# A change to a kernel

A Trainium2 kernel in raw Bass. Each change is traced through the code before it is run; then its result is given, and at the end why.

## The inputs

From the reference program:

~~~python
D_MODEL = 1024
BATCH = 1
SEQ = 256
DEPTH = 2
N_A = DEPTH // 2
N_B = DEPTH - N_A
N_META = 16
POOL_WINDOWS = (2, 4, 8, 16)
N_POOL_GROUPS = len(POOL_WINDOWS)
POOL_GROUP_DIM = D_MODEL // N_POOL_GROUPS
MAX_WINDOW = max(POOL_WINDOWS)
N_HEADS = 8
QK_NOPE_DIM = 128
QK_ROPE_DIM = 64
V_HEAD_DIM = 128
Q_LORA_RANK = 384
KV_LORA_RANK = 256
ROPE_THETA = 10000.0
ATTN_SCALE = (QK_NOPE_DIM + QK_ROPE_DIM) ** -0.5
Q_BLOCK = 128
N_EXPERT_GROUPS = 4
EXPERTS_PER_GROUP = 8
N_EXPERTS = N_EXPERT_GROUPS * EXPERTS_PER_GROUP
TOP_K_IN_GROUP = 2
D_EXPERT = 256
MOE_GROUP_ROWS = 256
RMS_EPS = 1e-6
NEG_INF = -1e30
D_FF = 2816
NORM_EPS = 1e-6
NSA_HEADS = 8
NSA_KV_HEADS = 2
NSA_GROUP = NSA_HEADS // NSA_KV_HEADS
NSA_HEAD_DIM = 64
CMP_BLOCK = 32
CMP_STRIDE = 16
SEL_BLOCK = 64
SEL_TOPK = 16
WINDOW = 512
FORCE_SCORE = 1e4
SSD_HEADS = 16
SSD_HEAD_DIM = 64
SSD_D_INNER = SSD_HEADS * SSD_HEAD_DIM
SSD_GROUPS = 2
SSD_STATE = 128
SSD_CONV = 4
SSD_CHUNK = 128
SSD_NORM_EPS = 1e-5
def setup_inputs(seed=0):
    out = dict(first_inputs(seed))
    for name, value in second_inputs(seed + 1).items():
        if name != "x":
            out[name + "_2"] = value
    return out
def setup_inputs(seed=0):
    import zlib
    import numpy as np
    out = dict(_drawn_inputs(seed))
    spreads = {}
    factors = {'b_q_norm': 3.362,
     'router_g_bias': 3.202,
     'a_cmp_pe_k_2': 191.128,
     'a_cmp_pe_v_2': 8.0,
     'c_w1_2': 8.0,
     'c_w2_2': 8.0,
     'c_ln_b_2': 5.739,
     'c_k_k_2': 7.438}
    for name, (base, spread) in spreads.items():
        noise = np.random.default_rng([zlib.crc32(name.encode()), seed]).standard_normal(out[name].shape)
        drawn = base * np.exp(spread * noise) if base else spread * noise
        out[name] = __import__('jax').numpy.asarray(drawn.astype(out[name].dtype))
    for name, factor in factors.items():
        out[name] = (out[name] * factor).astype(out[name].dtype)
    return out
~~~

## The kernel

This version passes the check below. Parts that the changes do not touch are left out, as marked.

~~~python
import math
from contextlib import ExitStack
import numpy as np
# ... lines 4 to 9 stand in the diff
P = 128
D = 1024
KT = D // P
SEQ = 256
N_META = 16
L1 = SEQ + N_META
Q_TILES_1 = [(0, 128), (128, 128), (256, 16)]
NEG = -1e30
EPS = [1e-6, 1e-5, 64e-5, 4e-6]
POOL_G = 4
POOL_WINDOWS = (2, 4, 8, 16)
HEADS = 8
NOPE = 128
ROPE = 64
# ... lines 24 to 27 left out
N_GROUPS = 4
PER_GROUP = 8
N_EXP = N_GROUPS * PER_GROUP
TURNS = N_EXP // 4
D_EXP = 256
CAP = 32
# ... lines 34 to 37 left out
HD = 64
CMP_BLOCK = 32
CMP_STRIDE = 16
N_CMP = (SEQ - CMP_BLOCK) // CMP_STRIDE + 1
SSD_HEADS = 16
SSD_GROUPS = 2
# ... lines 44 to 50 left out
RC = 32
# ... lines 52 to 57 left out
C_ID, C_ONE, C_CAUSAL, C_TRI, C_ROT, C_HEAD = 0, 128, 256, 384, 512, 640
C_COS, C_SIN = 768, 768 + L1
C_CMPM = C_SIN + L1
# ... lines 61 to 68 stand in the diff
def constants():
    c = np.zeros((P, C_END), np.float32)
# ... lines 71 to 88 left out
    tc = np.arange(RC)
    c[:, C_RWK:C_RWK + RC] = (p[:, None] % RC) < tc[None, :]
# ... lines 91 to 98 stand in the diff
def pool_counts():
    t = np.arange(L1)
# ... lines 101 to 103 left out
UNIT = 2048
# ... lines 105 to 136 left out
def pack_ffn(gate, up, down):
    g, u = (np.asarray(w).reshape(KT, P, FF_T, P).transpose(2, 1, 0, 3).reshape(FF_T, P, KT * P) for w in (gate, up))
    gu = np.concatenate([g, u], axis=2)
# ... lines 140 to 142 left out
def pack_experts(gate, up, down):
    g, u = (np.asarray(w).reshape(TURNS, 4, KT, P, D_EXP).transpose(0, 2, 3, 1, 4) for w in (gate, up))
# ... lines 145 to 154 stand in the diff
    first = [np.concatenate([i[f"a_cmp_w1_{kind}_2"][0].reshape(CMP_BLOCK, HD, HD).transpose(1, 0, 2).reshape(HD, -1)] * 2) for kind in "kv"]
    rows = [np.concatenate([i[f"a_cmp_pe_{kind}_2"][0].T] * 2) for kind in "kv"]
    second = [np.concatenate([i[f"a_cmp_w2_{kind}_2"][0]] * 2) for kind in "kv"]
    return np.concatenate([w.reshape(-1) for w in first]), np.concatenate(rows + second, axis=1).reshape(-1)
# ... lines 159 to 165 stand in the diff
    MOE_ORDER += _next[0:4] + [("dn", 4 * _i + n) for n in range(4)] + _next[4:]
def unit_order():
# ... lines 168 to 212 left out
    for layer in range(2):
# ... lines 214 to 237 left out
        self.sem = nc.alloc_semaphore(name)
# ... lines 239 to 242 left out
    def at(self, n):
        return self.sem, self.base + n
    def one(self):
        self.given += 1
        return self.sem, 1
# ... lines 248 to 257 left out
        self.units, at = [], {}
# ... lines 259 to 272 left out
        self.slot, self.before, self.turn = [], [], []
        used, turns = [s - SLOTS for s in range(SLOTS)], [0] * (SLOTS + EXTRA)
        for u, (name, _, _, _) in enumerate(self.units):
# ... lines 276 to 284 left out
    def take(self, name, i=0):
        assert self.units[self.taken][:2] == (name, i), (self.units[self.taken], name, i)
        self.taken += 1
        return self.taken - 1
# ... lines 289 to 292 left out
    def buf(self, u):
        _, _, rows, n = self.units[u]
        if self.slot[u] < SLOTS:
            return self.W[0:rows, self.slot[u], 0:n]
        return self.extra[0:rows, self.slot[u] - SLOTS, 0:n]
# ... lines 298 to 313 left out
        self.xn = nc.alloc_sbuf_tensor("xn", [P, KT, L1], F32)
        self.sq = nc.alloc_sbuf_tensor("sq", [P, KT, L1], F32)
        self.rs = nc.alloc_sbuf_tensor("rs", [P, 2, L1], F32)
        self.cst = nc.alloc_sbuf_tensor("cst", [P, C_END], F32)
        self.vec = nc.alloc_sbuf_tensor("vec", [P, VEC_ROWS], F32)
        self.stream = Stream(nc, ins)
        self.ps = nc.alloc_psum_tensor("ps", [P, 8, 512], F32)
        self.small = nc.alloc_sbuf_tensor("small", [P, 8], F32)
        self.eps = nc.alloc_sbuf_tensor("eps", [P, len(EPS)], F32)
        self.dve_step, self.act_step = Signal(nc, "dve_step"), Signal(nc, "act_step")
    def sig(self, name):
        if name not in self.signals:
            self.signals[name] = self.spare.pop() if self.spare else Signal(self.nc, name)
        return self.signals[name].begin()
# ... lines 328 to 333 left out
    def fullest(self, engine, count):
        return engine.value_load(count[0:1, 0:1], min_val=0, max_val=L1)
    def con(self, at, n=P):
        return self.cst[:, at:at + n]
    def col(self, name, i=0, n=1):
        at = VEC_AT[name] + i
        return self.vec[:, at:at + n]
# ... lines 341 to 343 left out
def rms_norm(K, src, dst, gain, eps=1e-6, add_to=None, factor=1.0):
# ... lines 345 to 347 left out
    squared_a, squared_v = K.sig("squared"), K.sig("squared_v")
    summed, rooted, scaled, inverse = K.sig("summed"), K.sig("rooted"), K.sig("scaled"), K.sig("inverse")
# ... lines 350 to 383 left out
        self.name, self.x, self.store, self.T, self.token_tiles, self.by, self.after, self.onto = name, x, store, T, tiles, by, after, onto
# ... lines 385 to 393 left out
        self.K, self.group = K, group
        self.loads = [(g, b) for g in group for b in range(len(g.loads))]
    def run(self, before={}, banks=8):
        K, nc, S = self.K, self.K.nc, self.K.stream
        made = K.sig("lin_made")
# ... lines 399 to 439 left out
            def take(eng, by):
                for n, (i, (at, cw, tile)) in enumerate(tiles):
                    g, b = self.loads[i]
                    if g.by != by:
                        continue
                    if g.onto is not None:
                        eng.wait_ge(*done[id(g.onto)])
                    eng.wait_ge(*made.at(n + 1))
                    c = g.loads[b][0]
                    if g.token_tiles:
                        last = g.store(tile, c, cw, K.ps[0:g.token_tiles[tile][1], n % banks, 0:cw])
                    else:
                        last = g.store((c + at) // P, K.ps[0:cw, n % banks, 0:g.T])
                    last.then_inc(*stored[by].one())
# ... lines 454 to 462 left out
    nc, I = K.nc, K.ins
# ... lines 464 to 476 left out
def pool_mixer(K):
    nc, I = K.nc, K.ins
    gt = KT // POOL_G
    with ExitStack() as ctx:
        pad = max(POOL_WINDOWS)
        run = ctx.enter_context(nc.sbuf_tensor("run", [P, 2, KT, pad + L1], F32))
        S = K.stream
# ... lines 484 to 487 left out
        made, stored = K.sig("tile_made"), K.sig("tile_stored")
# ... lines 489 to 517 left out
        def _(pe):
            pe.wait_ge(*S.arrived(w_unit))
            for g in range(POOL_G):
                pe.wait_ge(*pooled.at(g + 1))
                for m in range(gt):
# ... lines 523 to 525 left out
                    mm.then_inc(*made.one())
def first_of(dve, K, mask, score, top):
    nc, n = K.nc, mask.shape[2]
    iota = K.con(C_IOTA + 8 - n, n).rearrange("p (a n) -> p a n", a=1).to_broadcast([P, 3, n])
# ... lines 530 to 547 stand in the diff
            u = S.take(f"moe_{what}_{layer}", j)
            if what == "gu":
                gu[j] = u
                S.free(u, gu_done.at(j + 1))
# ... lines 552 to 559 stand in the diff
            S.advance(sp)
        @block.tensor
# ... lines 562 to 568 stand in the diff
        @block.scalar
# ... lines 570 to 651 stand in the diff
        do(v.reduce_max(S(8, 9), G, AX))
# ... lines 653 to 666 stand in the diff
        do(v.scalar_tensor_tensor(out=S(24, 32), in0=S(40, 48), scalar=NEG, in1=S(24, 32), op0=ALU.mult, op1=ALU.add))
        do(v.reduce_max(S(11, 12), S(24, 32), AX))
        v.tensor_tensor(S(56, 57), S(11, 12), S(10, 11), ALU.subtract).then_inc(*ex.one())
# ... lines 670 to 711 stand in the diff
    hidT = sb("slot_hidT", [P, 2, ET, P])
    yt = sb("slot_y", [P, 2, D])
    s = lambda name: Signal(nc, f"slot_{name}_{layer}")
    sel_made, gated_made, x_made, xg_a, xg_v = s("sel"), s("gated"), s("x_made"), s("xg_a"), s("xg_v")
# ... lines 716 to 725 stand in the diff
                    pe.wait_ge(xg_v.sem, i)
# ... lines 727 to 735 stand in the diff
            pe.wait_ge(xg_v.sem, min(i + 2, TURNS))
# ... lines 737 to 739 left out
        def gate_up(i, ks):
            for k in ks:
                pe.wait_ge(*S.arrived(gu[KT * i + k]))
# ... lines 743 to 747 left out
                mm.then_inc(gu_done.sem, 1)
        def turn_hidden(i):
            pe.wait_ge(hid_made.sem, i + 1)
            pe.wait_ge(xg_a.sem, min(i + 2, TURNS))
            for m in range(ET):
                mm = nc.tensor.transpose(K.ps[:, 2, m * P:(m + 1) * P], hid[:, i % 2, m * P:(m + 1) * P], K.con(C_ID))
# ... lines 754 to 762 stand in the diff
                    for j in range(4):
                        R = slice(j * CAP, (j + 1) * CAP)
# ... lines 765 to 780 stand in the diff
            gate_up(i, (0, 1))
# ... lines 782 to 796 left out
            if i:
# ... lines 798 to 842 stand in the diff
                v.tensor_tensor(hid[:, (i - 1) % 2], sil[:, (i - 1) % 2], K.ps[:, (i - 1) % 2, D_EXP:2 * D_EXP], ALU.mult).then_inc(hid_made.sem, 1)
                dve.wait_ge(hid_turned.sem, i)
                v.tensor_copy(hidT[:, (i - 1) % 2], K.ps[:, 2, 0:ET * P].rearrange("p (m c) -> p m c", m=ET)).then_inc(hidT_made.sem, 1)
# ... lines 846 to 865 stand in the diff
    silu_made, gated = sg("silu_made"), sg("gated")
    gate_up_ready = lambda i, j: (gu_made.sem, 3 * i + j + 1) if j < 3 else gu_done.at(KT * (i + 1))
# ... lines 868 to 873 stand in the diff
        pe.wait_ge(copied.sem, 1)
        def gate_up(i, j):
            e = 4 * i + j
            if e:
                pe.wait_ge(hid_made.sem, ET * e)
# ... lines 879 to 891 left out
        for n, (i, half, j, m) in enumerate(downs):
# ... lines 893 to 898 left out
            for k in range(ET):
# ... lines 900 to 903 left out
                if n % 16 == 15:
                    mm.then_inc(dn_done.sem, 1)
            if n % 16 < 15:
                mm.then_inc(d_made.sem, 1)
    def scalar(act):
        for e in range(N_EXP):
            act.wait_ge(*gate_up_ready(*divmod(e, 4)))
            for m in range(ET):
# ... lines 912 to 918 stand in the diff
            for m in range(ET):
                dve.wait_ge(silu_made.sem, ET * e + m + 1)
                nc.vector.tensor_tensor(sil[:, e % 2, m], sil[:, e % 2, m], K.ps[:, 7, 0:L1], ALU.mult).then_inc(gated.sem, 1)
                dve.wait_ge(gated.sem, ET * e + m + 1)
                nc.vector.tensor_tensor(hid[:, e % 4, m], sil[:, e % 2, m], K.ps[:, 2 + m, 0:L1], ALU.mult).then_inc(hid_made.sem, 1)
        for n, (i, half, j, m) in enumerate(downs):
# ... lines 925 to 953 left out
def mla_heads(K, oT):
    nc, S = K.nc, K.stream
# ... lines 956 to 961 left out
    with ExitStack() as ctx:
        def sb(name, shape):
            return ctx.enter_context(nc.sbuf_tensor(name, shape, F32))
# ... lines 965 to 968 left out
        turn, latr = sb("mla_turn", [P, L1]), sb("lat_root", [P, 2, L1])
# ... lines 970 to 972 left out
        rs = K.rs[:, 1]
# ... lines 974 to 976 left out
        hk_made, hq_made, sq_made, summed, rooted = K.sig("hk_made"), K.sig("hq_made"), K.sig("squared"), K.sig("summed"), K.sig("rooted")
# ... lines 978 to 981 left out
        s_made, s_ready, e_made, p_ready = K.sig("s_made"), K.sig("s_ready"), K.sig("e_made"), K.sig("p_ready")
# ... lines 983 to 1168 left out
        def _(dve):
# ... lines 1170 to 1213 left out
            for u in range(n + 3):
                if u < n:
# ... lines 1216 to 1218 left out
                    ps, to = K.ps[:, u % 2], Sc[:, u % 3]
# ... lines 1220 to 1252 left out
def final_norm(K):
    nc = K.nc
    rms_norm(K, K.h[:], K.xn[:], K.col("final_norm", 0, KT))
    with nc.Block() as block:
# ... lines 1257 to 1263 stand in the diff
        self.made, self.squared, self.inverse = K.sig("out_made"), K.sig("out_rooted"), K.sig("out_inverse")
        self.scaled_v, self.scaled_a, self.turned = K.sig("out_scaled_v"), K.sig("out_scaled_a"), K.sig("out_turned")
# ... lines 1266 to 1270 left out
    def tensor(self, pe):
        nc, K = self.K.nc, self.K
        for t in range(2):
            pe.wait_ge(*self.scaled_v.at(t + 1))
            pe.wait_ge(*self.scaled_a.at(t + 1))
            for k in range(KT):
                mm = nc.tensor.transpose(K.ps[:, k // 2, k % 2 * SEQ + t * P:k % 2 * SEQ + (t + 1) * P], self.y[:, t, k * P:(k + 1) * P], K.con(C_ID))
                if t == 1 and k % 2 == 1:
                    mm.then_inc(*self.turned.one())
    def scalar(self, act):
        nc, K = self.K.nc, self.K
        eps = EPS.index(self.grow * 1e-6)
        for t in range(2):
            act.wait_ge(*self.made.at(t + 1))
            link(act, K.act_step, nc.scalar.activation(self.junk[:, t].rearrange("p (b n) -> p b n", b=2), self.bank(t), ACT.Square, accum_out=self.ss[:, 0, t:t + 1]))
            nc.scalar.activation(self.ss[:, 1, t:t + 1], self.ss[:, 0, t:t + 1], ACT.Sqrt, bias=K.eps[:, eps:eps + 1],
                                 scale=self.grow / D).then_inc(*self.squared.one())
            act.wait_ge(*self.inverse.at(t + 1))
            nc.scalar.activation(self.y[:, t, 512:], self.bank(t)[:, 1], ACT.Copy, scale=self.ss[:, 2, t:t + 1]).then_inc(*self.scaled_a.one())
    def vector(self, dve):
        nc, K = self.K.nc, self.K
        for t in range(2):
            dve.wait_ge(*self.squared.at(t + 1))
            nc.vector.reciprocal(self.ss[:, 2, t:t + 1], self.ss[:, 1, t:t + 1]).then_inc(*self.inverse.one())
            dve.wait_ge(*self.inverse.at(t + 1))
            nc.vector.tensor_scalar(self.y[:, t, 0:512], self.bank(t)[:, 0], self.ss[:, 2, t:t + 1], None, ALU.mult).then_inc(*self.scaled_v.one())
        for k in range(KT):
            dve.wait_ge(*self.turned.at(k // 2 + 1))
            nc.vector.scalar_tensor_tensor(out=K.h[:, k, 0:SEQ], in0=K.ps[:, k // 2, k % 2 * SEQ:(k % 2 + 1) * SEQ], scalar=self.gain[:, k:k + 1],
                                           in1=K.h[:, k, 0:SEQ], op0=ALU.mult, op1=ALU.add)
def ffn(K, name, g_in, g_out):
    nc, S = K.nc, K.stream
# ... lines 1303 to 1305 left out
    with ExitStack() as ctx:
        def sb(label, shape, dt=F32):
            return ctx.enter_context(nc.sbuf_tensor(f"{label}_{K.next()}", shape, dt))
        high, low = sb("ffn_wh", [P, parts, UNIT], F32R), sb("ffn_wl", [P, parts, UNIT], F32R)
# ... lines 1310 to 1312 left out
        sil, hid = sb("ffn_sil", [P, 2, SEQ]), sb("ffn_hid", [P, 2, SEQ])
        sq = K.sq[:, :, 0:SEQ]
        rs = K.rs[:, 1, 0:SEQ]
        x_high, x_split, squared, summed = K.sig("x_high"), K.sig("x_split"), K.sig("squared"), K.sig("squares_added")
        totalled, rooted = K.sig("summed"), K.sig("rooted")
# ... lines 1318 to 1322 left out
        last = len(FF_ORDER) - 1
# ... lines 1324 to 1450 left out
def nsa_ssd(K, gain, post_gain):
    nc = K.nc
    X = K.xn[:, :, 0:SEQ]
    xk = lambda k: X[:, k]
    xt = lambda k, t0, tn: X[:, k, t0:t0 + tn]
    with ExitStack() as outer:
        joined = outer.enter_context(nc.sbuf_tensor("joined", [P, 2, 512 + SSD_INNER], F32))
        with ExitStack() as ctx:
            def sb(name, shape):
                return ctx.enter_context(nc.sbuf_tensor(name, shape, F32))
# ... lines 1461 to 1464 left out
            with ExitStack() as inner:
                qkv = inner.enter_context(nc.sbuf_tensor("qkv", [P, 8, SEQ], F32))
                xbc = inner.enter_context(nc.sbuf_tensor("xbc", [P, XBC // P, SEQ], F32))
# ... lines 1468 to 1473 left out
        def turn(m):
            for j in range(2):
                for t in range(2):
                    at = (2 * m + j) * P
                    mm = nc.tensor.transpose(K.ps[:, m % 4, (2 * j + t) * P:(2 * j + t + 1) * P], joined[:, t, at:at + P], K.con(C_ID))
            return mm
        project_joined(K, turn, lambda feat, m: feat[:, 2 * m:2 * m + 2], (512 + SSD_INNER) // P, "ab_out", post_gain)
def branches(K, X, qkv, tv, xbc, z, cv, rows, dta, acs, joined):
    nc, S = K.nc, K.stream
    scale = HD ** -0.5
# ... lines 1484 to 1488 left out
    half = CMP_STRIDE
# ... lines 1490 to 1496 left out
        def sb(name, shape):
            return ctx.enter_context(nc.sbuf_tensor(name, shape, F32))
# ... lines 1499 to 1508 left out
        misc, first = S.take("cmp_misc"), [S.take("cmp_w1", j) for j in range(2)]
# ... lines 1510 to 1519 left out
        gated, conv_done = K.sig("gated"), K.sig("pooled")
        s_made, s_ready, e_made = K.sig("s_made"), K.sig("s_ready"), K.sig("e_made")
# ... lines 1522 to 1798 left out
    nc, S = K.nc, K.stream
    with ExitStack() as ctx:
        feat = ctx.enter_context(nc.sbuf_tensor(f"feat_{K.next()}", [P, n, SEQ], F32))
        made, taken, unit_done = K.sig("tile_made"), K.sig("tile_stored"), K.sig("unit_done")
# ... lines 1803 to 1848 left out
        def sb(name, shape):
            return ctx.enter_context(nc.sbuf_tensor(name, shape, F32))
# ... lines 1851 to 1855 left out
        ms = sb("ssd_ms", [P, 2, SSD_GROUPS, 2])
        made, taken = K.sig("tile_made"), K.sig("tile_stored")
# ... lines 1858 to 1905 left out
        made, s_ready, e_made, ready = K.sig("s_made"), K.sig("s_ready"), K.sig("e_made"), K.sig("p_ready")
# ... lines 1907 to 1991 left out
        def sb(name, shape):
            return ctx.enter_context(nc.sbuf_tensor(name, shape, F32))
# ... lines 1994 to 2019 left out
        def turn(m):
            at = K.ps[:, m % 4].rearrange("p (a q s t) -> p a s q t", a=2, q=4, s=2)
            for s in range(2):
                for a in range(2):
                    mm = nc.tensor.transpose(at[:, a, s], y[:, 2 * m + s, a * P:(a + 1) * P], K.con(C_ID))
            return mm
# ... lines 2026 to 2030 left out
        def sb(name, shape):
            return ctx.enter_context(nc.sbuf_tensor(name, shape, F32))
# ... lines 2033 to 2054 left out
        def vector(dve):
            nc.vector.tensor_tensor(xx[:, :, 1:], X[:, :, 0:SEQ - 1], X[:, :, 1:], ALU.subtract)
            link(dve, K.dve_step, nc.vector.tensor_scalar(xx[:, :, 0:1], X[:, :, 0:1], -1.0, None, ALU.mult))
            for i in MIX_ORDER:
                for kt in range(KT):
                    last = nc.vector.scalar_tensor_tensor(out=mix[i][:, kt], in0=xx[:, kt], scalar=K.col("c_mu_2", 8 * i + kt),
                                                          in1=X[:, kt], op0=ALU.mult, op1=ALU.add)
                last.then_inc(*mix_made.one())
        project.run(before={"vector": vector})
def rwkv_factors(K, mix_v, v, r, k, sg, a, kk, ar, cl):
    nc, S = K.nc, K.stream
# ... lines 2066 to 2070 left out
        kk_in, squared, summed, rooted = K.sig("s_ready"), K.sig("squared"), K.sig("summed"), K.sig("rooted")
# ... lines 2072 to 2116 left out
            def take(c):
                return nc.scalar.copy(v[:, c], K.ps[:, 4 + c % 4, 0:QW])
# ... lines 2119 to 2179 left out
    made, masked = K.sig("tile_made"), K.sig("tile_stored")
# ... lines 2181 to 2243 left out
        made, taken = K.sig("tile_made"), K.sig("tile_stored")
# ... lines 2245 to 2297 left out
        S, Sd = (room2[:, j * KT * HD:(j + 1) * KT * HD].rearrange("p (f i) -> p f i", i=HD) for j in range(2))
# ... lines 2299 to 2377 left out
def rwkv_output(K, y, v, low, g, bon, tmp):
    nc, S = K.nc, K.stream
    n = 4 * N_RC
    with ExitStack() as ctx:
        def sb(name, shape):
            return ctx.enter_context(nc.sbuf_tensor(name, shape, F32))
        st = sb("rw_st", [P, 4, n, 1])
        sq_in, sq_done, scaled = K.sig("exp_asked"), K.sig("exp_done"), K.sig("gated")
        g_made, g_taken = K.sig("lin_made"), K.sig("lin_stored_s")
        unit = S.take("ln_rows")
# ... lines 2388 to 2451 left out
def second_block(K):
    for layer in range(2):
        gain = lambda j: K.col("norm_gains_2", (6 * layer + j) * KT, KT)
# ... lines 2455 to 2461 left out
    K = Core(nc, ins)
    load_all(K)
    first_block(K)
    second_block(K)
    store_tokens(K, out)
# ... lines 2467 to 2477 stand in the diff
       "w_gate", "w_up", "w_down", "final_norm", "norm_gains_2", "ffn1_w_gate_2", "ffn1_w_up_2", "ffn1_w_down_2",
# ... lines 2479 to 2493 left out
~~~

## The check

Each version is built for the chip and then run in the instruction-level simulator with its race detector on. The run must end, and the outputs must be finite and agree with the reference within bounds. A version can fail by a data race, a semaphore race, a deadlock, NaN or inf, wrong values, a read of memory that it has not written, or a refusal by the build. The simulator fills memory that was never written with NaN and refuses most reads of bytes that still belong to an earlier tile.

## Change 1, to the kernel above

~~~diff
--- before.py
+++ after.py
@@ -4,6 +4,7 @@
 import concourse.bass as bass
 from concourse import mybir
 F32 = mybir.dt.float32
+F32R = mybir.dt.float32r
 ALU = mybir.AluOpType
 ACT = mybir.ActivationFunctionType
 AX = mybir.AxisListType.X
@@ -61,8 +62,9 @@
 C_RWK = C_CMPM + 2 * (N_CMP + 1)
 C_IOTA = C_RWK + 2 * RC
 C_HSEL = C_IOTA + 8
-C_TRI1 = C_HSEL + 2
-C_SLOT = C_TRI1 + P
+C_TWO = C_HSEL + 2
+C_QUART = C_TWO + N_GROUPS + N_EXP
+C_SLOT = C_QUART + 1
 C_SINH = C_SLOT + CAP
 C_TAIL = C_SINH + L1
 C_END = C_TAIL + N_META
@@ -91,8 +93,9 @@
     c[:, C_RWK + RC:C_RWK + 2 * RC] = (p[:, None] % RC) <= tc[None, :]
     c[:, C_IOTA:C_IOTA + 8] = 8.0 - np.arange(8)
     c[:, C_HSEL:C_HSEL + 2] = (p[:, None] // 64) == np.arange(2)[None, :]
-    c[:, C_TRI1:C_TRI1 + P] = p[:, None] < p[None, :]
-    c[:, C_SLOT:C_SLOT + CAP] = np.arange(CAP)
+    c[:, C_TWO:C_QUART] = p[:, None] % 64 == np.arange(N_GROUPS + N_EXP)[None, :]
+    c[:, C_QUART] = p % 32 == 0
+    c[:, C_SLOT:C_SLOT + CAP] = 1 + np.arange(CAP)
     c[:, C_SINH:C_SINH + L1] = np.where(p[:, None] % 64 < 32, -1.0, 1.0) * c[:, C_SIN:C_SIN + L1]
     c[:, C_TAIL:C_TAIL + N_META] = np.where(np.arange(N_META)[None, :] <= p[:, None] % 32 - 16, 0.0, NEG)
     return c
@@ -145,10 +148,11 @@
     gu = np.concatenate([g, u], axis=4)
     dn = np.asarray(down).reshape(TURNS, 4, D_EXP // P, P, 2, 512).transpose(0, 4, 2, 3, 1, 5)
     return np.ascontiguousarray(gu).reshape(-1), np.ascontiguousarray(dn).reshape(-1)
-ROUTER = KT * (N_GROUPS + N_EXP) + N_GROUPS + N_EXP
+ROUTER = KT * 64 + N_GROUPS + N_EXP
 CMP_MISC = 2 * CMP_BLOCK + 2 * HD
 def pack_router(i, layer):
-    w = np.concatenate([i["router_g"][layer], i["router_e"][layer]], axis=1).reshape(KT, P, -1).transpose(1, 0, 2).reshape(P, -1)
+    w = np.concatenate([i["router_g"][layer], i["router_e"][layer]], axis=1)
+    w = np.pad(w, ((0, 0), (0, 64 - w.shape[1]))).reshape(KT, P, -1).transpose(1, 0, 2).reshape(P, -1)
     b = np.concatenate([i["router_g_bias"][layer], i["router_e_bias"][layer]])
     return np.concatenate([w, np.broadcast_to(b[None], (P, len(b)))], axis=1).reshape(-1)
 def pack_compress(i):
@@ -159,7 +163,7 @@
 FF_ORDER = [("gu", b) for b in range(4)]
 for _u in range(FF_T // 2):
     FF_ORDER += [("dn", _u)] + [("gu", b) for b in (2 * _u + 4, 2 * _u + 5) if b < FF_T]
-EXTRA = 4
+EXTRA = 6
 MOE_ORDER = [("gu", k) for k in range(KT)]
 for _i in range(TURNS):
     _next = [("gu", KT * (_i + 1) + k) for k in range(KT) if _i + 1 < TURNS]
@@ -530,18 +534,19 @@
     link(dve, K.dve_step, nc.vector.tensor_tensor(score, mask, iota, ALU.mult))
     link(dve, K.dve_step, nc.vector.reduce_max(top, score, AX))
     link(dve, K.dve_step, nc.vector.tensor_tensor(mask, score, top.to_broadcast([P, 3, n]), ALU.is_equal))
-def moe(K, layer):
+def moe(K, layer, gain):
     nc, S = K.nc, K.stream
     with ExitStack() as ctx:
         def sb(name, shape, dt=F32):
             return ctx.enter_context(nc.sbuf_tensor(f"{name}_{layer}", shape, dt))
         gate, pos = sb("gate", [P, 3, N_EXP]), sb("pos", [P, 3, N_EXP])
         count = sb("count", [1, 1], mybir.dt.int32)
-        xt = sb("xt", [P, 3, D])
+        xh, xl, xr = sb("xh", [P, 2, D], F32R), sb("xl", [P, 2, D], F32R), sb("xr", [N_META, D])
+        small = sb("small", [P, 3, 64])
         S.extra = sb("w_extra", [P, EXTRA, UNIT])
         counted, placed, priced = K.sig("counted"), K.sig("pos_ready"), K.sig("gates_ready")
-        x_taken = K.sig("x_taken")
-        routing = route(K, layer, ctx, gate, pos, count, xt, counted, placed, priced, x_taken)
+        x_taken, xl_made = K.sig("x_taken"), K.sig("xl_made")
+        routing = route(K, layer, ctx, gain, small, gate, pos, count, (xh, xl, xr), counted, placed, priced, x_taken, xl_made)
         gu_done, dn_done = K.sig("experts_gu_done"), K.sig("experts_dn_done")
         gu, dn = {}, {}
         for what, j in MOE_ORDER:
@@ -552,8 +557,8 @@
             else:
                 dn[j] = u
                 S.free(u, dn_done.at(j + 1))
-        over_all = experts_over_all(K, layer, ctx, gate, priced, gu, dn, gu_done, dn_done)
-        in_slots = experts_in_slots(K, layer, ctx, gate, pos, xt, placed, x_taken, gu, dn, gu_done, dn_done)
+        in_slots = experts_in_slots(K, layer, ctx, gate, pos, (xh, xl, xr), placed, x_taken, xl_made, gu, dn, gu_done, dn_done)
+        over_all = experts_over_all(K, layer, ctx, small, in_slots["room"], in_slots["first_taken"], gate, priced, gu, dn, gu_done, dn_done)
         block = ctx.enter_context(nc.Block())
         @block.sync
         def _(sp):
@@ -562,7 +567,9 @@
         def _(pe):
             routing["tensor"](pe)
             pe.wait_ge(*counted.at(1))
-            with pe.If(K.fullest(pe, count) > CAP):
+            fullest = K.fullest(pe, count)
+            in_slots["tensor_first"](pe)
+            with pe.If(fullest > CAP):
                 over_all["tensor"](pe)
             with pe.Else():
                 in_slots["tensor"](pe)
@@ -570,82 +577,131 @@
         def _(act):
             routing["scalar"](act)
             act.wait_ge(*counted.at(1))
-            with act.If(K.fullest(act, count) > CAP):
+            fullest = K.fullest(act, count)
+            in_slots["scalar_first"](act)
+            with act.If(fullest > CAP):
                 over_all["scalar"](act)
             with act.Else():
                 in_slots["scalar"](act)
         @block.vector
         def _(dve):
-            routing["vector"](dve)
+            routing["vector"](dve, in_slots["vector_first"])
             dve.wait_ge(*counted.at(1))
-            with dve.If(K.fullest(dve, count) > CAP):
+            fullest = K.fullest(dve, count)
+            in_slots["vector_second"](dve)
+            with dve.If(fullest > CAP):
                 over_all["vector"](dve)
             with dve.Else():
                 in_slots["vector"](dve)
         gu_done.given += KT * TURNS
         dn_done.given += 4 * TURNS
         S.extra = None
-def route(K, layer, ctx, gate, pos, count, xt, counted, placed, priced, x_taken):
+def route(K, layer, ctx, gain, small, gate, pos, count, x, counted, placed, priced, x_taken, xl_made):
     nc, S_ = K.nc, K.stream
     nr = N_GROUPS + N_EXP
+    xh, xl, xr = x
     def sb(name, shape):
         return ctx.enter_context(nc.sbuf_tensor(f"{name}_{layer}", shape, F32))
     unit = S_.take(f"router_{layer}")
-    wr = S_.buf(unit)[:, 0:KT * nr].rearrange("p (k n) -> p k n", n=nr)
-    bias = S_.buf(unit)[:, KT * nr:]
+    wr = S_.buf(unit)[:, 0:KT * 64].rearrange("p (k n) -> p k n", n=64)
+    bias = S_.buf(unit)[:, KT * 64:]
     lg = sb("lg", [P, 3, nr])
-    small = sb("small", [P, 3, 64])
     mask = sb("mask", [P, 3, N_EXP])
     logits, biased = K.sig("logits"), K.sig("biased")
+    scaled, squared, summed, rooted = K.sig("scaled"), K.sig("squared"), K.sig("summed"), K.sig("rooted")
+    sums_out, logits_out, by_tokens, inverse = K.sig("squared_v"), K.sig("made"), K.sig("s_made"), K.sig("inverse")
     ex, exd = K.sig("exp_asked"), K.sig("exp_done")
     x_turned, chosen, found = K.sig("t_made"), K.sig("chosen"), K.sig("placed")
     S_.free(unit, biased.at(1))
+    sums, lgT = K.rs[:, 0], K.rs[:, 1]
+    AT = 288
     def tensor(pe):
         pe.wait_ge(*S_.arrived(unit))
-        for i, (t0, tn) in enumerate(Q_TILES_1):
-            for k in range(KT):
-                mm = nc.tensor.matmul(K.ps[0:tn, 6, i * nr:(i + 1) * nr], K.xn[:, k, t0:t0 + tn], wr[:, k], start=k == 0, stop=k == KT - 1)
+        for k in range(KT):
+            pe.wait_ge(*scaled.at(k + 1))
+            g = 64 * (k % 2)
+            mm = nc.tensor.matmul(K.ps[g:g + 64, 6, 0:L1], wr[:, k], K.xn[:, k], start=k < 2, stop=k >= KT - 2, tile_position=(0, g))
         mm.then_inc(*logits.one())
-        for n in range(6):
-            i, half = divmod(n, 2)
+        for k in range(KT):
+            pe.wait_ge(*squared.at(k + 1))
+            g = 32 * (k % 4)
+            mm = nc.tensor.matmul(K.ps[g:g + 32, 7, 0:L1], K.con(C_ONE, 32), K.sq[:, k], start=k < 4, stop=k >= KT - 4, tile_position=(0, g))
+        mm.then_inc(*summed.one())
+        def turn(n):
+            half, i = divmod(n, 3)
             t0, tn = Q_TILES_1[i]
             for k in range(4):
                 mm = nc.tensor.transpose(K.ps[0:tn, n, k * P:(k + 1) * P], K.xn[:, 4 * half + k, t0:t0 + tn], K.con(C_ID))
             mm.then_inc(*x_turned.one())
+        turn(0)
+        pe.wait_ge(*sums_out.at(1))
+        for i, (t0, tn) in enumerate(Q_TILES_1):
+            mm = nc.tensor.matmul(K.ps[0:tn, 7, AT + i:AT + i + 1], sums[:, t0:t0 + tn], K.con(C_QUART, 1), start=True, stop=True)
+        mm.then_inc(*by_tokens.one())
+        pe.wait_ge(*logits_out.at(1))
+        for i, (t0, tn) in enumerate(Q_TILES_1):
+            mm = nc.tensor.matmul(K.ps[0:tn, 6, AT + i * nr:AT + (i + 1) * nr], lgT[:, t0:t0 + tn], K.con(C_TWO, nr), start=True, stop=True)
+        mm.then_inc(*by_tokens.one())
+        for n in range(1, 6):
+            turn(n)
         pe.wait_ge(*chosen.at(1))
         for j, (t0, kn_) in enumerate(Q_TILES_1):
             mm = nc.tensor.matmul(K.ps[0:1, 7, 3 * N_EXP:4 * N_EXP], K.cst[0:kn_, C_ONE:C_ONE + 1], mask[0:kn_, j], start=j == 0, stop=j == 2)
-        for i, (t0, tn) in enumerate(Q_TILES_1):
+        for i in range(3):
             for j in range(i + 1):
                 kn_ = Q_TILES_1[j][1]
-                before = K.cst[0:kn_, C_TRI1:C_TRI1 + tn] if j == i else K.cst[0:kn_, C_ONE:C_ONE + tn]
-                mm = nc.tensor.matmul(K.ps[0:tn, 7, i * N_EXP:(i + 1) * N_EXP], before, mask[0:kn_, j], start=j == 0, stop=j == i)
+                before = K.cst[0:kn_, C_TRI:C_TRI + P] if j == i else K.cst[0:kn_, C_ONE:C_ONE + P]
+                mm = nc.tensor.matmul(K.ps[:, 7, i * N_EXP:(i + 1) * N_EXP], before, mask[0:kn_, j], start=j == 0, stop=j == i)
         mm.then_inc(*found.one())
     def scalar(act):
         def take(n):
-            i, half = divmod(n, 2)
+            half, i = divmod(n, 3)
             tn = Q_TILES_1[i][1]
+            to = (xh[:, i] if i < 2 else xr[:])[:, half * 512:(half + 1) * 512]
             act.wait_ge(*x_turned.at(n + 1))
-            return nc.scalar.copy(xt[0:tn, i, half * 512:(half + 1) * 512], K.ps[0:tn, n])
-        take(0)
+            return nc.scalar.activation(to, K.ps[0:tn, n], ACT.Copy, scale=small[0:tn, i, 21:22])
+        for k in range(KT):
+            nc.scalar.activation(K.sq[:, k], K.h[:, k], ACT.Square).then_inc(*squared.one())
+        act.wait_ge(*summed.at(1))
+        nc.scalar.copy(sums, K.ps[:, 7, 0:L1]).then_inc(*sums_out.one())
+        act.wait_ge(*by_tokens.at(2))
+        eps = EPS.index(1e-6)
+        nc.scalar.activation(small[:, 0:2, 20:21].rearrange("p i a -> p (i a)"), K.ps[:, 7, AT:AT + 2], ACT.Sqrt, bias=K.eps[:, eps:eps + 1], scale=1.0 / D)
+        nc.scalar.activation(small[0:N_META, 2, 20:21], K.ps[0:N_META, 7, AT + 2:AT + 3], ACT.Sqrt, bias=K.eps[0:N_META, eps:eps + 1],
+                             scale=1.0 / D).then_inc(*rooted.one())
+        act.wait_ge(*inverse.at(1))
+        for n in range(3):
+            last = take(n)
+        last.then_inc(*x_taken.one())
         act.wait_ge(*ex.at(1))
         nc.scalar.activation(small[:, :, 4:8], small[:, :, 0:4], ACT.Exp).then_inc(*exd.one())
-        for n in range(1, 5):
-            take(n)
+        for n in range(3, 6):
+            last = take(n)
+        last.then_inc(*x_taken.one())
         act.wait_ge(*ex.at(2))
         nc.scalar.activation(small[:, :, 57:58], small[:, :, 56:57], ACT.Exp).then_inc(*exd.one())
-        take(5).then_inc(*x_taken.one())
-    def vector(dve):
+    def vector(dve, build_first):
         def do(ins):
             link(dve, K.dve_step, ins)
         v = nc.vector
         S = lambda a, b: small[:, :, a:b]
-        v.memset(mask[:], 0.0)
+        groups = lambda ap: ap.rearrange("p t (g e) -> p t g e", g=N_GROUPS)
+        of_group = S(12, 16).rearrange("p t (g e) -> p t g e", e=1).to_broadcast([P, 3, N_GROUPS, PER_GROUP])
+        in_group = lambda a: S(a, a + PER_GROUP).rearrange("p t (g e) -> p t g e", g=1).to_broadcast([P, 3, N_GROUPS, PER_GROUP])
+        for k in range(KT):
+            v.tensor_scalar(K.xn[:, k], K.h[:, k], gain[:, k:k + 1], None, ALU.mult).then_inc(*scaled.one())
+        do(v.memset(small[:], 1.0))
         do(v.memset(lg[:], 0.0))
+        dve.wait_ge(*logits.at(1))
+        v.tensor_copy(lgT, K.ps[:, 6, 0:L1]).then_inc(*logits_out.one())
+        dve.wait_ge(*rooted.at(1))
+        v.reciprocal(S(21, 22), S(20, 21)).then_inc(*inverse.one())
+        dve.wait_ge(*inverse.at(1))
         dve.wait_ge(*S_.arrived(unit))
-        dve.wait_ge(*logits.at(1))
+        dve.wait_ge(*by_tokens.at(2))
         for i, (t0, tn) in enumerate(Q_TILES_1):
-            last = v.tensor_tensor(lg[0:tn, i], K.ps[0:tn, 6, i * nr:(i + 1) * nr], bias[0:tn], ALU.add)
+            last = v.scalar_tensor_tensor(out=lg[0:tn, i], in0=K.ps[0:tn, 6, AT + i * nr:AT + (i + 1) * nr], scalar=small[0:tn, i, 21:22], in1=bias[0:tn],
+                                          op0=ALU.mult, op1=ALU.add)
         last.then_inc(*biased.one())
         dve.wait_ge(*biased.now())
         G = lg[:, :, 0:N_GROUPS]
@@ -653,14 +709,8 @@
         v.tensor_tensor(S(0, 4), G, S(8, 9).to_broadcast([P, 3, 4]), ALU.subtract).then_inc(*ex.one())
         do(v.tensor_tensor(S(12, 16), G, S(8, 9).to_broadcast([P, 3, 4]), ALU.is_equal))
         first_of(dve, K, S(12, 16), S(16, 20), S(9, 10))
-        for g in range(N_GROUPS):
-            E = lg[:, :, N_GROUPS + g * PER_GROUP:N_GROUPS + (g + 1) * PER_GROUP]
-            m = S(12 + g, 13 + g).to_broadcast([P, 3, PER_GROUP])
-            if g == 0:
-                do(v.tensor_tensor(S(24, 32), E, m, ALU.mult))
-            else:
-                do(v.tensor_tensor(S(32, 40), E, m, ALU.mult))
-                do(v.tensor_tensor(S(24, 32), S(24, 32), S(32, 40), ALU.add))
+        do(v.tensor_tensor(groups(mask[:]), groups(lg[:, :, N_GROUPS:nr]), of_group, ALU.mult))
+        do(v.reduce_sum(S(24, 32), mask[:].rearrange("p t (g e) -> p t e g", g=N_GROUPS), AX))
         do(v.reduce_max(S(10, 11), S(24, 32), AX))
         do(v.tensor_tensor(S(40, 48), S(24, 32), S(10, 11).to_broadcast([P, 3, 8]), ALU.is_equal))
         first_of(dve, K, S(40, 48), S(32, 40), S(9, 10))
@@ -670,42 +720,42 @@
         do(v.tensor_tensor(S(48, 56), S(24, 32), S(11, 12).to_broadcast([P, 3, 8]), ALU.is_equal))
         first_of(dve, K, S(48, 56), S(32, 40), S(9, 10))
         do(v.tensor_tensor(S(24, 32), S(40, 48), S(48, 56), ALU.add))
-        for g in range(N_GROUPS):
-            for i, (t0, tn) in enumerate(Q_TILES_1):
-                last = v.tensor_tensor(mask[0:tn, i, g * PER_GROUP:(g + 1) * PER_GROUP], small[0:tn, i, 24:32],
-                                       small[0:tn, i, 12 + g:13 + g].to_broadcast([tn, PER_GROUP]), ALU.mult)
-        last.then_inc(*chosen.one())
+        v.tensor_tensor(groups(mask[:]), in_group(24), of_group, ALU.mult).then_inc(*chosen.one())
+        def low(half):
+            at = slice(half * 512, (half + 1) * 512)
+            for i in range(2):
+                last = v.scalar_tensor_tensor(out=xl[:, i, at], in0=K.ps[:, 3 * half + i], scalar=small[:, i, 21:22], in1=xh[:, i, at],
+                                              op0=ALU.mult, op1=ALU.subtract)
+            last.then_inc(*xl_made.one())
+        dve.wait_ge(*x_taken.at(1))
+        low(0)
+        dve.wait_ge(*found.at(1))
+        do(v.reduce_max(small[0:1, 0, 63:64], K.ps[0:1, 7, 3 * N_EXP:4 * N_EXP], AX))
+        v.tensor_copy(count[:], small[0:1, 0, 63:64]).then_inc(*counted.one())
+        v.tensor_tensor(pos[:], K.ps[:, 7, 0:3 * N_EXP].rearrange("p (t e) -> p t e", t=3), mask[:], ALU.mult).then_inc(*placed.one())
+        dve.wait_ge(*placed.at(1))
+        build_first(dve, 0)
+        dve.wait_ge(*x_taken.at(2))
+        low(1)
         dve.wait_ge(*exd.at(2))
         do(v.reduce_sum(S(58, 59), S(4, 8), AX))
         do(v.tensor_scalar(S(59, 60), S(57, 58), 1.0, None, ALU.add))
         do(v.tensor_tensor(S(60, 61), S(58, 59), S(59, 60), ALU.mult))
         do(v.reciprocal(S(61, 62), S(60, 61)))
-        dve.wait_ge(*found.at(1))
-        do(v.reduce_max(small[0:1, 0, 63:64], K.ps[0:1, 7, 3 * N_EXP:4 * N_EXP], AX))
-        v.tensor_copy(count[:], small[0:1, 0, 63:64]).then_inc(*counted.one())
-        for i, (t0, tn) in enumerate(Q_TILES_1):
-            last = v.scalar_tensor_tensor(out=pos[0:tn, i], in0=K.ps[0:tn, 7, i * N_EXP:(i + 1) * N_EXP], scalar=1.0, in1=mask[0:tn, i],
-                                          op0=ALU.add, op1=ALU.mult)
-        do(last)
-        for i, (t0, tn) in enumerate(Q_TILES_1):
-            last = v.tensor_scalar(pos[0:tn, i], pos[0:tn, i], -1.0, None, ALU.add)
-        last.then_inc(*placed.one())
         do(v.tensor_tensor(S(62, 63), S(61, 62), S(57, 58), ALU.mult))
         do(v.tensor_tensor(S(32, 40), S(40, 48), S(61, 62).to_broadcast([P, 3, 8]), ALU.mult))
         do(v.tensor_tensor(S(24, 32), S(48, 56), S(62, 63).to_broadcast([P, 3, 8]), ALU.mult))
         do(v.tensor_tensor(S(32, 40), S(32, 40), S(24, 32), ALU.add))
-        for g in range(N_GROUPS):
-            last = v.tensor_tensor(gate[:, :, g * PER_GROUP:(g + 1) * PER_GROUP], S(32, 40),
-                                   S(12 + g, 13 + g).to_broadcast([P, 3, PER_GROUP]), ALU.mult)
-        last.then_inc(*priced.one())
+        v.tensor_tensor(groups(gate[:]), in_group(32), of_group, ALU.mult).then_inc(*priced.one())
         dve.wait_ge(*priced.now())
     return {"tensor": tensor, "scalar": scalar, "vector": vector}
-def experts_in_slots(K, layer, ctx, gate, pos, xt, placed, x_taken, gu, dn, gu_done, dn_done):
+def experts_in_slots(K, layer, ctx, gate, pos, x, placed, x_taken, xl_made, gu, dn, gu_done, dn_done):
     nc, S = K.nc, K.stream
     ET = D_EXP // P
-    def sb(name, shape):
-        return ctx.enter_context(nc.sbuf_tensor(f"{name}_{layer}", shape, F32))
-    sel, gated = sb("sel", [P, 2, 3, P]), sb("sel_gated", [P, 2, 3, P])
+    xh, xl, xr = x
+    def sb(name, shape, dt=F32):
+        return ctx.enter_context(nc.sbuf_tensor(f"{name}_{layer}", shape, dt))
+    sel, selr, gated = sb("sel", [P, 2, 2, P], F32R), sb("sel_rest", [N_META, 2, P]), sb("sel_gated", [P, 2, 3, P])
     xg = sb("xg", [P, 2, KT, P])
     spread = sb("spread", [P, 2, L1])
     sil, hid = sb("slot_sil", [P, 2, D_EXP]), sb("slot_hid", [P, 2, D_EXP])
@@ -716,10 +766,13 @@
     spread_made, spread_taken = s("spread"), s("spread_out")
     silu_made, hid_made, hid_turned, hidT_made = s("silu"), s("hid"), s("turn"), s("hidT")
     y_taken, back, added = s("y_out"), s("back"), s("added")
-    def tensor(pe):
+    def tensor(pe, first=False):
         def gather(i, halves):
             pe.wait_ge(sel_made.sem, i + 1)
             for half in halves:
+                if i == 0:
+                    pe.wait_ge(*x_taken.at(half + 1))
+                    pe.wait_ge(*xl_made.at(half + 1))
                 if half == 0 and i >= 2:
                     pe.wait_ge(hidT_made.sem, i - 1)
                 if half == 1 and i >= 1:
@@ -727,9 +780,11 @@
                 if half == 1 and i >= 2:
                     pe.wait_ge(spread_taken.sem, i - 1)
                 for k in range(4):
-                    for t, (t0, tn) in enumerate(Q_TILES_1):
-                        f = (4 * half + k) * P
-                        mm = nc.tensor.matmul(K.ps[:, 2 + half, k * P:(k + 1) * P], xt[0:tn, t, f:f + P], sel[0:tn, i % 2, t], start=t == 0, stop=t == 2)
+                    f, to = (4 * half + k) * P, K.ps[:, 2 + half, k * P:(k + 1) * P]
+                    for t in range(2):
+                        nc.tensor.matmul(to, xh[:, t, f:f + P], sel[:, i % 2, t], start=t == 0, stop=False)
+                        nc.tensor.matmul(to, xl[:, t, f:f + P], sel[:, i % 2, t], start=False, stop=False)
+                    mm = nc.tensor.matmul(to, xr[:, f:f + P], selr[:, i % 2], start=False, stop=True)
                 mm.then_inc(x_made.sem, 1)
         def turn_gates(i):
             pe.wait_ge(gated_made.sem, i + 1)
@@ -754,9 +809,9 @@
             mm.then_inc(hid_turned.sem, 1)
         def down(i):
             pe.wait_ge(hidT_made.sem, i + 1)
-            if i:
-                pe.wait_ge(y_taken.sem, i)
             for half in range(2):
+                if i:
+                    pe.wait_ge(y_taken.sem, 2 * i - 1 + half)
                 for k in range(ET):
                     u = dn[4 * i + 2 * half + k]
                     pe.wait_ge(*S.arrived(u))
@@ -765,16 +820,19 @@
                         mm = nc.tensor.matmul(K.ps[R, 4 + half, :], hidT[:, i % 2, k, R], S.buf(u)[:, j * 512:(j + 1) * 512],
                                               start=k == 0, stop=k == ET - 1, tile_position=(0, j * CAP))
                     mm.then_inc(dn_done.sem, 1)
+                if half == 0 and i == TURNS - 1:
+                    by_token(i, range(0, 4))
         def by_token(i, ms):
-            pe.wait_ge(y_taken.sem, i + 1)
+            pe.wait_ge(y_taken.sem, 2 * i + 1 + ms[0] // 4)
             pe.wait_ge(spread_taken.sem, i + 1)
             for m in ms:
                 if KT * i + m >= 2:
                     pe.wait_ge(added.sem, KT * i + m - 1)
                 nc.tensor.matmul(K.ps[:, 6 + m % 2, 0:L1], yt[:, i % 2, m * P:(m + 1) * P], spread[:, i % 2],
                                  start=True, stop=True).then_inc(back.sem, 1)
-        pe.wait_ge(*x_taken.at(1))
-        gather(0, (0, 1))
+        if first:
+            gather(0, (0, 1))
+            return
         for i in range(TURNS):
             pe.wait_ge(xg_a.sem, i + 1)
             pe.wait_ge(xg_v.sem, i + 1)
@@ -798,45 +856,56 @@
                 by_token(i - 1, range(4, KT))
         turn_hidden(TURNS - 1)
         down(TURNS - 1)
-        by_token(TURNS - 1, range(KT))
-    def scalar(act):
+        by_token(TURNS - 1, range(4, KT))
+    def scalar(act, first=False):
         def take_x(i):
             act.wait_ge(x_made.sem, 2 * i + 1)
             nc.scalar.copy(xg[:, i % 2, 0:4], K.ps[:, 2].rearrange("p (k s) -> p k s", k=4)).then_inc(xg_a.sem, 1)
-        take_x(0)
+        if first:
+            take_x(0)
+            return
         for i in range(TURNS + 1):
             if i:
                 act.wait_ge(*gu_done.at(KT * i))
                 nc.scalar.activation(sil[:, (i - 1) % 2], K.ps[:, (i - 1) % 2, 0:D_EXP], ACT.Silu).then_inc(silu_made.sem, 1)
-                act.wait_ge(*dn_done.at(4 * i))
-                nc.scalar.copy(yt[:, (i - 1) % 2].rearrange("p (a n) -> p a n", a=2), K.ps[:, 4:6, :]).then_inc(y_taken.sem, 1)
+                for half in range(2):
+                    act.wait_ge(*dn_done.at(4 * i - 2 + 2 * half))
+                    nc.scalar.copy(yt[:, (i - 1) % 2, half * 512:(half + 1) * 512], K.ps[:, 4 + half]).then_inc(y_taken.sem, 1)
             if i + 1 < TURNS:
                 take_x(i + 1)
             if i < TURNS:
                 act.wait_ge(spread_made.sem, i + 1)
                 nc.scalar.copy(spread[:, i % 2], K.ps[:, 3, 0:L1]).then_inc(spread_taken.sem, 1)
-    def vector(dve):
+    def vector(dve, first=0):
         v = nc.vector
         slots = lambda ap: ap.rearrange("p (e c) -> p e c", c=CAP)
         column = lambda ap, tn: ap.rearrange("p (e a) -> p e a", a=1).to_broadcast([tn, 4, CAP])
-        def build(i):
+        def choose(i):
             if i >= 2:
                 dve.wait_ge(spread_made.sem, i - 1)
             for t, (t0, tn) in enumerate(Q_TILES_1):
                 iota = K.cst[0:tn, C_SLOT:C_SLOT + CAP].rearrange("p (a c) -> p a c", a=1).to_broadcast([tn, 4, CAP])
-                last = v.tensor_tensor(slots(sel[0:tn, i % 2, t]), iota, column(pos[0:tn, t, 4 * i:4 * i + 4], tn), ALU.is_equal)
+                to = sel[:, i % 2, t] if t < 2 else selr[:, i % 2]
+                last = v.tensor_tensor(slots(to), iota, column(pos[0:tn, t, 4 * i:4 * i + 4], tn), ALU.is_equal)
             last.then_inc(sel_made.sem, 1)
+        def price(i):
             dve.wait_ge(sel_made.sem, i + 1)
             for t, (t0, tn) in enumerate(Q_TILES_1):
-                last = v.tensor_tensor(slots(gated[0:tn, i % 2, t]), slots(sel[0:tn, i % 2, t]), column(gate[0:tn, t, 4 * i:4 * i + 4], tn), ALU.mult)
+                chosen = sel[:, i % 2, t] if t < 2 else selr[:, i % 2]
+                last = v.tensor_tensor(slots(gated[0:tn, i % 2, t]), slots(chosen), column(gate[0:tn, t, 4 * i:4 * i + 4], tn), ALU.mult)
             last.then_inc(gated_made.sem, 1)
         def take_x(i):
             dve.wait_ge(x_made.sem, 2 * i + 2)
             v.tensor_copy(xg[:, i % 2, 4:8], K.ps[:, 3].rearrange("p (k s) -> p k s", k=4)).then_inc(xg_v.sem, 1)
-        dve.wait_ge(*placed.at(1))
-        build(0)
-        build(1)
-        take_x(0)
+        if first == 1:
+            choose(0)
+            return
+        if first == 2:
+            take_x(0)
+            return
+        price(0)
+        choose(1)
+        price(1)
         for i in range(TURNS + 1):
             if i:
                 dve.wait_ge(silu_made.sem, i)
@@ -846,20 +915,23 @@
             if i + 1 < TURNS:
                 take_x(i + 1)
             if i + 2 < TURNS:
-                build(i + 2)
+                choose(i + 2)
+                price(i + 2)
             if i:
                 for m in range(KT):
                     dve.wait_ge(back.sem, KT * (i - 1) + m + 1)
                     v.tensor_tensor(K.h[:, m], K.h[:, m], K.ps[:, 6 + m % 2, 0:L1], ALU.add).then_inc(added.sem, 1)
-    return {"tensor": tensor, "scalar": scalar, "vector": vector}
-def experts_over_all(K, layer, ctx, gate, priced, gu, dn, gu_done, dn_done):
+    return {"tensor": tensor, "scalar": scalar, "vector": vector, "tensor_first": lambda pe: tensor(pe, True),
+            "scalar_first": lambda act: scalar(act, True), "vector_first": lambda dve, i: vector(dve, 1),
+            "vector_second": lambda dve: vector(dve, 2), "room": yt, "first_taken": (xg_a, xg_v)}
+def experts_over_all(K, layer, ctx, small, room, first_taken, gate, priced, gu, dn, gu_done, dn_done):
     nc, S = K.nc, K.stream
     ET = D_EXP // P
     def sb(name, shape):
         return ctx.enter_context(nc.sbuf_tensor(f"{name}_{layer}", shape, F32))
     gT = sb("gT", [N_EXP, L1])
-    sil = sb("sil", [P, 2, ET, L1])
-    hid = sb("hid", [P, 4, ET, L1])
+    sil = room[:].rearrange("p a d -> p (a d)")[:, 0:2 * ET * L1].rearrange("p (b m t) -> p b m t", b=2, m=ET)
+    hid = K.sq[:].rearrange("p (j m) t -> p j m t", m=ET)
     sg = lambda name: Signal(nc, f"all_{name}_{layer}")
     turned, copied, gate_spread = sg("turned"), sg("copied"), sg("gate_spread")
     gu_made, hid_made, d_made, d_taken = sg("gu_made"), sg("hid_made"), sg("d_made"), sg("d_taken")
@@ -868,6 +940,10 @@
     downs = [(i, half, j, m) for i in range(TURNS) for half in range(2) for j in range(4) for m in range(4)]
     def tensor(pe):
         pe.wait_ge(*priced.at(1))
+        for taken in first_taken:
+            pe.wait_ge(taken.sem, 1)
+        for i, (t0, tn) in enumerate(Q_TILES_1):
+            nc.tensor.matmul(K.ps[:, 6, t0:t0 + tn], small[0:tn, i, 21:22].to_broadcast([tn, P]), K.cst[0:tn, C_ID:C_ID + tn], start=True, stop=True)
         for i, (t0, tn) in enumerate(Q_TILES_1):
             mm = nc.tensor.transpose(K.ps[0:N_EXP, 7, t0:t0 + tn], gate[0:tn, i], K.cst[0:tn, C_ID:C_ID + tn])
         mm.then_inc(turned.sem, 1)
@@ -912,7 +988,10 @@
                 nc.scalar.activation(sil[:, e % 2, m], K.ps[:, m, 0:L1], ACT.Silu).then_inc(silu_made.sem, 1)
     def vector(dve):
         dve.wait_ge(turned.sem, 1)
-        nc.vector.tensor_copy(gT[:], K.ps[0:N_EXP, 7, 0:L1]).then_inc(copied.sem, 1)
+        nc.vector.tensor_copy(gT[:], K.ps[0:N_EXP, 7, 0:L1])
+        for k in range(KT):
+            last = nc.vector.tensor_tensor(K.xn[:, k], K.xn[:, k], K.ps[:, 6, 0:L1], ALU.mult)
+        last.then_inc(copied.sem, 1)
         def hidden(e):
             dve.wait_ge(gate_spread.sem, e + 1)
             dve.wait_ge(*gate_up_ready(*divmod(e, 4)))
@@ -1257,7 +1336,6 @@
         @block.vector
         def _(dve):
             nc.vector.tensor_copy(K.h[:, :, 0:SEQ], K.xn[:, :, N_META:])
-F32R = mybir.dt.float32r
 class PostNorm:
     def __init__(self, K, gain, factor):
         self.K, self.gain, self.grow = K, gain, factor ** -2
@@ -2467,11 +2545,9 @@
 def first_block(K):
     rms_norm(K, K.h[:], K.xn[:], K.col("a_norm", 0, KT))
     pool_mixer(K)
-    rms_norm(K, K.h[:], K.xn[:], K.col("ffn_norm", 0, KT))
-    moe(K, 0)
+    moe(K, 0, K.col("ffn_norm", 0, KT))
     mla(K)
-    rms_norm(K, K.h[:], K.xn[:], K.col("ffn_norm", KT, KT))
-    moe(K, 1)
+    moe(K, 1, K.col("ffn_norm", KT, KT))
     final_norm(K)
 INS = ["x", "meta_tokens", "a_norm", "a_w", "a_scale", "b_norm", "b_w_dq", "b_q_norm", "b_w_uq", "b_w_o", "kv_norm",
        "w_dkv", "kv_lat_norm", "w_uk", "w_uv", "ffn_norm", "router_g", "router_g_bias", "router_e", "router_e_bias",
~~~

### Trace

1. Hunks in order.
- `F32R` moves to the top of the file.
- Constants: `C_TRI1` goes. `C_TWO` (36 columns) and `C_QUART` (1 column) come in, and `C_SLOT` becomes 1-based.
- The router weights are padded to 64 columns per k, and `ROUTER` = 548.
- `EXTRA` goes from 4 to 6.
- `moe`: `xt` becomes `xh`, `xl` (F32R) and `xr` (16 rows). `small` is allocated outside `route`, and part of turn 0 is hoisted before the `If`.
- `route`: absorbs the norm. It uses `K.rs`, `K.sq`, banks 6 and 7 with columns from 288, and the signals scaled, squared, summed, rooted, sums_out, logits_out, by_tokens and inverse.
- Slots: split gather, `y_taken` counted twice a turn, `build` split into `choose` and `price`.
- Over-all: `sil` lies in `yt` and `hid` in `K.sq`. Bank 6 spreads 1/rms, and `xn` is scaled in place.
- Both `rms_norm` calls before `moe` are removed.

2. Logits. For k=0, g=0, output partitions 0:64, start. For k=1, g=64, partitions 64:128, start. k=2..5 accumulate; k=6 and 7 stop. Do two open groups in bank 6 clear each other's bits? The zero region is bank × written quadrants (Trainium skill, PSUM page); quadrants 0-1 and 2-3 are disjoint. Padding rows 36..63 and 100..127 are zeros from `np.pad`. `C_TWO` is `p % 64 == n`, so the second matmul adds rows n and 64+n, which is the full sum.

3. Squares. k and k+4 share quadrant k%4, with start for k<4. Each quadrant holds 32 equal rows of its partial sum, and `C_QUART` picks rows 0, 32, 64 and 96, so the total is right. Columns 288..290 of bank 7 are written after `sums_out.at(1)`, ACT's copy. Bank 6 columns 288..395 are written after `logits_out.at(1)`, DVE's copy. Both stay within 512. ACT reads bank 7 after `by_tokens.at(2)`, DVE bank 6 likewise. PE's next work is `turn(1..5)` in banks 1..5, so no bank is shared.

4. Is `small` written by ACT (column 20) while the memset is open? `do(v.memset(small[:], 1.0))` links before the `lgT` copy. That copy increments `logits_out`, PE waits on it, and ACT waits on `by_tokens.at(2)`: ordered. Rows 16..127 of tile 2 stay 1.0, so the full reciprocal reads written, finite data. Column 21 survives, because scratch uses 0:20 and 24:64.

5. Who fills `K.xn` now? DVE writes h·gain, eight `scaled` increments. PE waits k+1 for each matmul, so the transposes come after all eight. ACT's `take` multiplies by column 21, which completes the norm, and `lg` uses the same scalar. ACT reads `K.h` for Square while DVE reads it too; nobody writes it then.

6. Groups. `of_group` is [P,3,4,1] broadcast to [P,3,4,8], and `mask` = lg × group flag. Reducing the view `p t e g` over g gives [P,3,8], as the old four products did. The final `mask` covers every row, so the removed memset is not missed. PE reads only `mask[0:kn_, j]`, so the junk rows of tile 2 do not enter. All three position groups write 128 partitions, and `pos` reads columns 0:96 on every partition: all written.

7. Positions are now inclusive if `C_TRI` is p ≤ t. Its definition is left out; the removed strict twin `C_TRI1` beside it suggests as much. First chosen token gives 1, `C_SLOT` starts at 1, and an unchosen token gives 0, which matches no slot. The count matmul in bank 7 columns 96:128 finishes before the next start; clearing bits leaves its data.

8. High and low parts. ACT takes n=0,1,2 (banks 0..2) and increments `x_taken` once, then n=3,4,5 and once more. ACT is strict FIFO, so the last increment covers its predecessors. `low(0)` reads banks 0,1 after `x_taken.at(1)`; `low(1)` reads 3,4 after `at(2)`. Gather half 0 writes bank 2 after `x_taken` 1 and `xl_made` 1. Half 1 writes bank 3 after 2 and 2, so DVE's read of bank 3 is over. Operands: `xh`, `xl` and `sel` are all F32R; `xr` and `selr` are both F32. The five matmuls form one group, with start only at t=0 on `xh` and stop on `xr`. Each next k starts only after the former group has ended.

9. Can the hoisting lock up? PE issues all turns before waiting for `chosen`. ACT's second takes need `ex` 1, given early by DVE. DVE reaches `low(1)` after `choose(0)`, and PE's `sel_made` 1 comes from there. ACT's `ex` 2 is incremented before `chosen`. `vector_second` waits for `x_made` 2, which needs only `xl_made` 2. No cycle. `count` is loaded after `counted.at(1)` on each engine and is not rewritten.

10. In the Else branch, DVE does `price(0)`, `choose(1)`, `price(1)`. `choose(2)` waits for `spread_made` 1, PE work after gather(0), so slot 0 of `sel` is free.

11. `y_taken`. Turn i, half h, is increment 2i+1+h. `down(1)` half 0 waits 1 and half 1 waits 2; `down(7)` waits 13 and 14. `by_token(i, 0..3)` waits 2i+1, and 4..7 waits 2i+2. Last trip: `down(7)` half 0 brings `dn_done` to 30. ACT at i=8 waits `4*8-2` = 30, copies bank 4 and gives 15. `by_token(7, range(0,4))` waits 15, then half 1 brings 32 and ACT gives 16. `added` there is at least 55 for m=0, and DVE has given 56 from turn 6. Could ACT overwrite `yt` slot (i-1)%2 while by_token(i-3) reads it? PE issued by_token(i-3) before down(i-1) half 0, and matmuls complete in program order. Some by_token calls stand in left-out lines; a range straddling 4 would be short one count, which the printed calls do not do.

12. Over-all branch. PE waits `priced` and both `first_taken`, so banks 2 and 3 are read out. The stationary operand is the broadcast of `small[0:tn, i, 21:22]` against identity; each column t of bank 6 becomes 1/rms(t). `turned` on the later transposes covers it. DVE then scales `xn` in place and increments `copied`, which PE waits for. `yt` has 2048 floats and 1088 are needed. `K.sq` is 8×272 = 4×2×272, and its readers ended at `summed`.

13. Space. Growth is 16384 (extra) + 8192 (x parts) − 13056 (sil, hid) − 364 (constants) = 11156 bytes. `SLOTS` and some tensors are left out, so no total can be formed; the parts visible in `moe` come to about 138 KiB without `W`. Eight slots would add 64 KiB and still fit under about 208 KiB.

14. The `K.sig` signals used together in `moe` have distinct names, each with its own base. The router buffer is freed at `biased`, after PE's `logits` and DVE's bias read.

15. Weighing: no fault was found on the printed lines. The riskiest new access is gather half 1 into bank 3 against DVE's `low(1)`, closed by `pe.wait_ge(*xl_made.at(half + 1))`. The remaining doubts are the space total, the left-out by_token calls and `C_TRI`. The forecast is a pass.

Verdict before the run: it passes the check (chance of passing: 83 in 100).

### Result

The version passed the check. It also gave the right result on a Trainium2 chip.

## Why change 1 passed

A near version failed with a data race:

~~~text
RaceCondition: Single-core race (core 0)
WRITE(small_0) without proper synchronization with prior op WRITE(small_0) which is DVE instruction #45, but this WRITE is only synchronized with DVE instructions through #44.
Prior Instruction I-4496 : DVE Memset out=[dt.float32@small_0_set:[[192, 128], [1, 192]]] mode=Const constant=1065353216 
Current Instruction I-4277 : ACT Activation wait:S[s_made]>=1 out=[dt.float32@small_0_set+20:[[192, 128], [64, 2]]] in=[dt.float32@ps_set+3872:[[4096, 128], [1, 2]], dt.float32@eps_set:[[4, 128], [1, 1]], 0.0009765625, 0] func=ActivationFunctionType.Sqrt 
Prior Instruction Traceback:
  File
~~~

From that version to this one:

~~~diff
--- before.py
+++ after.py
@@ -665,5 +665,5 @@
         act.wait_ge(*summed.at(1))
         nc.scalar.copy(sums, K.ps[:, 7, 0:L1]).then_inc(*sums_out.one())
-        act.wait_ge(*by_tokens.at(1))
+        act.wait_ge(*by_tokens.at(2))
         eps = EPS.index(1e-6)
         nc.scalar.activation(small[:, 0:2, 20:21].rearrange("p i a -> p (i a)"), K.ps[:, 7, AT:AT + 2], ACT.Sqrt, bias=K.eps[:, eps:eps + 1], scale=1.0 / D)
@@ -691,5 +691,5 @@
         for k in range(KT):
             v.tensor_scalar(K.xn[:, k], K.h[:, k], gain[:, k:k + 1], None, ALU.mult).then_inc(*scaled.one())
-        v.memset(small[:], 1.0)
+        do(v.memset(small[:], 1.0))
         do(v.memset(lg[:], 0.0))
         dve.wait_ge(*logits.at(1))
~~~

`v.memset(small[:], 1.0)` on DVE writes all 192 columns of `small`. ACT's first `Sqrt` then writes column 20 of tiles 0 and 1 in the same tensor. If the memset landed later, 1.0 would replace the root.

The near version waited `by_tokens.at(1)`. That value follows the square sums: ACT's copy gives `sums_out`, and PE answers with the `C_QUART` matmuls. The only DVE work behind this chain is the eight `scaled` multiplies, which come before the memset. The message says so: the memset is DVE #45, and the ACT write is synchronised only through #44. Its input `ps_set+3872` is 7·512 + 288, the `AT` columns of bank 7.

The passing version waits `by_tokens.at(2)`. The second increment follows `pe.wait_ge(*logits_out.at(1))`, and DVE's `lgT` copy gives `logits_out` after the memsets. `do(...)` also makes DVE wait for the `small` memset itself. So the chain is memset, copy, PE, ACT.

The deciding rule, from the message and the code, is that a wait orders only what precedes the increments behind it. The `do(...)` alone could not help at value 1, since that chain never reaches the memset. Whether `at(2)` alone would do was not run.

The version also gave the right result on the chip.

The trace in hindsight. The forecast was right. Step 4 decided it: it asked whether `small` is written by ACT while the memset is open, and followed the link, `logits_out` and `by_tokens.at(2)` to "ordered". That is the chain the near version lacked.



The recounts hold: `ROUTER` 548, `y_taken` 13 and 14 for `down(7)`, `dn_done` 30 then 32, 1088 of 2048 floats, growth of 11156 bytes.

Step 7 guessed at the left-out `C_TRI`, step 11 at the by_token calls not printed, and step 13 at eight slots. The pass settles that the build finds room, that the positions agree with 1-based slots, and that the simulator finds no race in the signals of step 14. Step 15 named a different access as riskiest, also ordered by its quoted wait.

To carry over. When a new memset of a shared scratch tensor precedes another engine's partial write, trace the exact semaphore value that engine waits for back to the memset's engine, and check that the increment behind it is the memset's own or sits on a later compute instruction of that engine, as on the `lgT` copy here, or comes after a wait or an explicit drain that covers the memset.
